# A change to a kernel

A Trainium2 kernel in raw Bass. Each change is traced through the code before it is run; then its result is given, and at the end why.

## The inputs

From the reference program:

~~~python
D_MODEL = 1024
BATCH = 1
SEQ = 256
DEPTH = 1
RWKV_WIDTH = D_MODEL // 2
RWKV_HEAD = 64
RWKV_HEADS = RWKV_WIDTH // RWKV_HEAD
DECAY_RANK = 64
AAA_RANK = 64
GATE_RANK = 128
RWKV_SPLITS = (RWKV_WIDTH, 2 * RWKV_WIDTH, 3 * RWKV_WIDTH,
               3 * RWKV_WIDTH + DECAY_RANK, 3 * RWKV_WIDTH + DECAY_RANK + AAA_RANK)
N_RWKV_COLS = 3 * RWKV_WIDTH + DECAY_RANK + AAA_RANK + GATE_RANK
LNX_EPS = 64e-5
S5_WIDTH = D_MODEL // 2
S5_GROUP = 16
S5_GROUPS = S5_WIDTH // S5_GROUP
S5_STATE = 64
STEP_MIN = 1e-3
STEP_MAX = 1e-1
N_IN_COLS = N_RWKV_COLS + S5_WIDTH + 2 * D_MODEL
D_FF = 256 * ((8 * D_MODEL // 3 + 255) // 256)
CONV_WIDTH = 3
NORM_EPS = 1e-6
DEPTH_2 = 2
CTX_LEN = 256
GRID_W = 64
GLA_HEADS = 4
GLA_KEY = D_MODEL // 2
GLA_VAL = D_MODEL
GLA_DK = GLA_KEY // GLA_HEADS
GLA_DV = GLA_VAL // GLA_HEADS
GLA_GATE_RANK = 16
GLA_TAU = 16.0
GLA_CHUNK = 64
MLA_HEADS = D_MODEL // 128
MLA_Q_RANK = 3 * D_MODEL // 8
MLA_KV_RANK = D_MODEL // 4
MLA_NOPE = 128
def setup_inputs(seed=0):
    out = dict(first_inputs(seed))
    for name, value in second_inputs(seed + 1).items():
        if name != "x":
            out[name + "_2"] = value
    return out
def setup_inputs(seed=0):
    import zlib
    import numpy as np
    out = dict(_drawn_inputs(seed))
    spreads = {}
    factors = {'b_gate': 8.0,
     'rwkv_w2': 8.0,
     'rwkv_lnx_b': 4.528,
     's5_a_re': 8.0,
     's5_b_glu': 8.0,
     'ffn_conv_b': 3.477,
     'ctx_2': 8.0,
     'c_ctx_2': 8.0,
     'b_ada_2': 6.305,
     'b_in_2': 8.0,
     'gla_wa_f_2': 8.0,
     'gla_ba_f_2': 44.443,
     'gla_wa_b_2': 8.0,
     'gla_ba_b_2': 33.67,
     'gla_norm_g_2': 8.0,
     'mla_q_norm_2': 8.0,
     'mla_kv_norm_2': 8.0,
     'mla_wuq_2': 8.0,
     'mla_wukv_2': 6.327,
     'mla_wo_2': 6.447,
     'conv_dw_2': 2.856,
     'conv_db_2': 8.0,
     'conv_ln_g_2': 35.404,
     'conv_ln_b_2': 64.0,
     'ffn_db_2': 8.0}
    for name, (base, spread) in spreads.items():
        noise = np.random.default_rng([zlib.crc32(name.encode()), seed]).standard_normal(out[name].shape)
        drawn = base * np.exp(spread * noise) if base else spread * noise
        out[name] = __import__('jax').numpy.asarray(drawn.astype(out[name].dtype))
    for name, factor in factors.items():
        out[name] = (out[name] * factor).astype(out[name].dtype)
    return out
~~~

## The kernel

This version passes the check below. Parts that the changes do not touch are left out, as marked.

~~~python
from contextlib import ExitStack
import numpy as np
import concourse.bass as bass
from concourse import mybir
P = 128
F32 = mybir.dt.float32
U32 = mybir.dt.uint32
ALU = mybir.AluOpType
ACT = mybir.ActivationFunctionType
AX_X = mybir.AxisListType.X
D = 1024
DT = D // P
TX = 256
# ... lines 14 to 25 left out
FT = FF1 // P
LAYERS = 2
# ... lines 28 to 34 left out
IN0 = dict(q=0, k=512, v=1024, r=2048, f=3072, b=3088, cq=3104, ckv=3488, kr=3744, ca=3808, cg=4832, gate=5856)
# ... lines 36 to 45 left out
RING = 6
WARM = 12
SLAB = 8
# ... lines 49 to 51 left out
def swapped(n):
    out = []
    for c in range(64):
        axis, half, f = c // 32, (c // 16) % 2, c % 16
# ... lines 56 to 67 left out
def shape_tables():
# ... lines 69 to 99 left out
    part = np.zeros((P, P))
    part[[64 * e + s for e in range(2) for s in swapped(64)], np.arange(P)] = 1
    return one, np.concatenate(mats + masks + [rope, twice.astype(np.float32), part.astype(np.float32)], 1)
ONE_NAMES = ["ident", "blk64", "low16 up16", "lowoff id64", "up64 upd64", "strips"]
# ... lines 104 to 149 left out
class Ffn:
    def __init__(self, tag, l, up, down, n, src, ready, z, zz, u, turns, down_turns, wsum, part):
        self.tag, self.l, self.up, self.down, self.hn, self.src, self.ready = tag, l, up, down, n // 2, src, ready
        self.z, self.zz, self.u, self.turns, self.down_turns, self.wsum, self.part = z, zz, u, turns, down_turns, wsum, part
    def key(self, m):
        return (self.tag, "up", m)
    def down_key(self, q):
        return (self.tag, "dn", q // len(DOWN), q % len(DOWN))
    def cols(self, c):
# ... lines 159 to 170 left out
        self.hn, self.wsum, self.part, self.seq = hn, wsum, part, seq
    def before(self, key, back=1):
# ... lines 173 to 176 left out
        self.sem, self.table, self.n = sem, table, 0
    def step(self, name=None):
        self.n += 1
        if name is not None:
            self.table[name] = (self.sem, self.n)
        return 1
def build(nc, t_in, out, known):
    table, stream, slab_last, job_of, slab_at = {}, [], {}, {}, {}
    ctx = ExitStack()
    with ctx:
        total = 53200
        sb = ctx.enter_context(nc.sbuf_tensor("sb", [P, total], F32))
        ps = ctx.enter_context(nc.psum_tensor("ps", [P, BANKS, 512], F32))
        sem = lambda n: ctx.enter_context(nc.semaphore(n))
        vector_steps, scalar_steps, pool_steps = sem("vector_steps"), sem("scalar_steps"), sem("pool_steps")
        tensor_jobs = sem("tensor_jobs")
        slab_loaded = [sem(f"slab_loaded{i}") for i in range(RING)]
        loaded = {n: sem("loaded_" + n) for n in ("x0", "x1", "par", "one", "rows1", "s5", "two0", "two1", "rowsl0", "rowsl1", "cond", "ctx")}
# ... lines 195 to 213 left out
        C = {n: one[:, i, :] for i, n in enumerate(ONE_NAMES)}
# ... lines 215 to 217 left out
        mod = alloc(LAYERS, 48, 2)
        X = alloc(DT, 512)
        eps_col = alloc(4)
        q_bias = alloc(LAYERS, 4)
        coef = alloc(LAYERS * 2, 2 * DT, 2)
        cond = alloc(DT, CONDW)
        base_top = top[0]
        def pc(key, i=0, n=1):
# ... lines 226 to 229 left out
        T, A, V, G = (Steps(x, table) for x in "TAVG")
        def step_of(step):
            if not known:
                return tensor_jobs, 1
            return names[known[step][0]], known[step][1]
        def at(step):
            return step_of(step)[1]
# ... lines 237 to 305 left out
        ffn1 = Ffn("f1", 0, "ffn_w_up", "ffn_w_down", TX, h, ("V", ("n3", "n", DT - 1)),
# ... lines 307 to 310 left out
        H = alloc(DT, 512)
# ... lines 312 to 328 left out
        S = alloc(2, GH, GDV)
# ... lines 330 to 339 left out
        Y = sb[:, b2_mark + 4864:b2_mark + 8960].rearrange("p (a b) -> p a b", b=512)
# ... lines 341 to 367 left out
        lnS = alloc(512)
        lnq = alloc(2, 512)
        gtc = alloc(DT, 512)
# ... lines 371 to 412 left out
        def open_job(key, hold=False):
            while jobs[0] % BANKS in held:
                jobs[0] += 1
            b = jobs[0] % BANKS
            jobs[0] += 1
            if hold:
                held.add(b)
            if b in bank_job:
                pe.wait_ge(*step_of(("free", bank_job[b])))
            bank_job[b] = key
            job_of[key] = b
            return ps[:, b, :]
        open_slabs = []
        def close_job(key):
            for s in open_slabs:
                slab_last[s] = ("job", key)
            open_slabs.clear()
            return T.step(("job", key))
# ... lines 431 to 435 left out
        def tile(name, l, r0, c):
            i = len(stream)
            stream.append((name, l, r0, c))
            s = i // SLAB
            if i % SLAB == 0:
                pe.wait_ge(slab_loaded[s % RING], 16 * (s // RING + 1))
            if i % SLAB == SLAB - 1:
                open_slabs.append(s)
            return ring[:, s % RING, i % SLAB, :]
        def tile4(name, l, r0, c):
# ... lines 446 to 450 left out
            first = tile(name, l, r0, c)
# ... lines 452 to 475 left out
        def v_block_sums(key, buf, free):
# ... lines 477 to 481 left out
            half = lambda s, q: ring[:, s % RING, 4 * q:4 * q + 4, :]
# ... lines 483 to 494 left out
            part_product(b, a11, src(0, 0), True).then_inc(tensor_jobs, T.step(("job", (key, "P1"))))
# ... lines 496 to 501 left out
            part_product(c, sums[0], turn(0), True).then_inc(tensor_jobs, T.step(("job", (key, "P5"))))
            pe.wait_ge(vector_steps, at(("S2", key)))
            pe.wait_ge(scalar_steps, at(("P1", key)))
            part_product(b, sums[1], turn(1), False).then_inc(tensor_jobs, T.step(("job", (key, "P6"))))
            a = open_job((key, "a"))[:, 0:hn]
            part_product(a, a12, src(1, 0), True).then_inc(tensor_jobs, T.step(("job", (key, "a"))))
            pe.wait_ge(vector_steps, at(("S3", key)))
            pe.wait_ge(scalar_steps, at(("P6", key)))
            part_product(b, a21, turn(2), False).then_inc(tensor_jobs, T.step(("job", (key, "P7"))))
            pe.wait_ge(vector_steps, at(("S4", key)))
            pe.wait_ge(scalar_steps, at(("P5", key)))
            part_product(c, sums[2], src(1, 1), False).then_inc(tensor_jobs, T.step(("job", (key, "c"))))
# ... lines 514 to 531 left out
            act.wait_ge(tensor_jobs, at(("job", (key, name))))
# ... lines 533 to 537 left out
            act.wait_ge(tensor_jobs, at(("job", (key, "b"))))
# ... lines 539 to 546 left out
            ve.wait_ge(tensor_jobs, at(("job", (key, "a"))))
# ... lines 548 to 551 left out
            ve.wait_ge(tensor_jobs, at(("job", (key, "c"))))
# ... lines 553 to 562 left out
        def t_pair(g, key, s, name, l, c1, c2, ready=None, first=False, product=part_product):
# ... lines 564 to 570 left out
            product(b, a11, src(0, 0), True).then_inc(tensor_jobs, T.step(("job", (key, "P1"))))
# ... lines 572 to 577 left out
            product(c, sums[0], turn(0), True).then_inc(tensor_jobs, T.step(("job", (key, "P5"))))
            pe.wait_ge(vector_steps, at(("S2", key)))
            pe.wait_ge(scalar_steps, at(("P1", key)))
            product(b, sums[1], turn(1), False).then_inc(tensor_jobs, T.step(("job", (key, "P6"))))
            a = open_job((key, "a"))[:, 0:hn]
            product(a, a12, src(1, 0), True).then_inc(tensor_jobs, T.step(("job", (key, "a"))))
            pe.wait_ge(vector_steps, at(("S3", key)))
            pe.wait_ge(scalar_steps, at(("P6", key)))
            product(b, a21, turn(2), False).then_inc(tensor_jobs, T.step(("job", (key, "P7"))))
            pe.wait_ge(vector_steps, at(("S4", key)))
            pe.wait_ge(scalar_steps, at(("P5", key)))
            product(c, sums[2], src(1, 1), False).then_inc(tensor_jobs, T.step(("job", (key, "c"))))
# ... lines 590 to 606 left out
        def a_pair_part(g, key, i, scale=1.0, bias=None):
            name, bk, read = UP_PARTS[i]
            old = g.before(key)
            act.wait_ge(tensor_jobs, at(("job", (key, name))))
# ... lines 611 to 619 left out
        def v_pair_parts(g, key, dst, scale=1.0, view=lambda x: x, then=None):
# ... lines 621 to 626 left out
                    ve.wait_ge(tensor_jobs, at(("job", (key, job))))
# ... lines 628 to 661 left out
                        ins.then_inc(tensor_jobs, T.step(("job", (f.tag, "dn", p, bk))))
# ... lines 663 to 677 left out
        def v_down_parts(f, p, dst, store=None, first_done=None):
            if p == 0:
                down_sums(f, 1)
            for q in (3 * p + 2, 3 * p + 3):
                if q < 12:
                    down_sums(f, q)
            got = {n_: ((f.tag, "dn", p, bk), x) for n_, bk, x in DOWN_BANKS}
            def ps_of(n_):
                key, x = got[n_]
                ve.wait_ge(tensor_jobs, at(("job", key)))
                return bank(key)[:, x * f.hn:(x + 1) * f.hn]
            def done(bk):
                table[("free", (f.tag, "dn", p, bk))] = ("V", V.n)
            def add(to, a, b):
                ve.wait_ge(vector_steps, V.n)
                ve.tensor_tensor(to, a, b, ALU.add).then_inc(vector_steps, V.step())
            def block(m, c, a, b, bk):
                add(dst(2 * p + m, c), a, b)
                table[(f.tag, "C", 2 * p + m, c)] = ("V", V.n)
                done(bk)
                if store is not None:
                    store(2 * p + m, c)
            p1, u = f.part[:, 0, :], f.part[:, 1, :]
            src = ps_of("P1")
            ve.wait_ge(vector_steps, V.n)
            ve.tensor_copy(p1, src).then_inc(vector_steps, V.step())
            block(0, 0, p1, ps_of("P2"), "A")
            add(u, p1, ps_of("P6"))
            add(p1, u, ps_of("P5"))
            block(0, 1, p1, ps_of("P3"), "C")
            if first_done is not None:
                first_done()
            add(u, u, ps_of("P7"))
            done("D")
            block(1, 1, u, ps_of("P5"), "B")
            block(1, 0, u, ps_of("P4"), "E")
            if p < 3:
                down_sums(f, 3 * p + 4)
        def project(key, name, l, ms, kt, rhs, n, ready=None):
            o = open_job(key)
            for i, c in enumerate(ms):
                for k in range(kt):
                    if ready is not None and i == 0:
                        pe.wait_ge(*step_of(ready(k)))
                    w = tile(name, l, k * P, c)
# ... lines 723 to 728 stand in the diff
                pe.wait_ge(*step_of(ready(k)))
                for j, (key, ms) in enumerate(jobs_):
                    for i, c in enumerate(ms):
                        w = tile(name, l, k * P, c)
                        ins = pe.matmul(o[j][:, i * n:(i + 1) * n], w, rhs(k), start=(k == 0 and i == 0), stop=(k == kt - 1), skip_group_check=True)
                        slab_done(ins, k == kt - 1)
                    if k == kt - 1:
                        ins.then_inc(tensor_jobs, T.step(("job", key)) if j < len(jobs_) - 1 else close_job(key))
        def bank(key):
            return ps[:, job_of[key], :]
        def ones_sum(key, src, kt, n, stat="ones"):
# ... lines 740 to 743 left out
        def a_norm(tag, src, ready=None):
            for k in range(DT):
                if ready is not None:
                    act.wait_ge(*step_of(ready(k)))
                act.activation(tmp8[:, k, :], src[:, k, :], ACT.Square).then_inc(scalar_steps, A.step((tag, "sq", k)))
            a_rstd(tag)
        def both_tables():
            act.add_instruction(mybir.InstLoadActFuncSet(name=nc.get_next_instruction_name(), engine=mybir.EngineType.Activation, act_func_set_id=LN_EXP_SET))
        def a_rstd(tag):
            both_tables()
            act.wait_ge(tensor_jobs, at(("job", (tag, "ms"))))
# ... lines 755 to 767 left out
        def v_norm(tag, src, dst, gain, resid=None):
# ... lines 769 to 778 left out
            ve.tensor_tensor(resid[:, k, :], resid[:, k, :], dst[:, k, :], ALU.add).then_inc(vector_steps, V.step((tag, "res", k)))
        def t_proj1(which, js):
            for j in js:
                c = (NRW if which == "u" else 0) + 2 * j * P
                project((which, j), "w_in", 0, [c, c + P], DT, lambda k: h[:, k, :], TX,
                        ready=(lambda k: ("n1", "n", k)) if (which, j) == ("u", 0) else None)
# ... lines 785 to 790 left out
                act.wait_ge(tensor_jobs, at(("job", (which, j))))
                act.copy(dst, bank((which, j)).rearrange("p (a b) -> p a b", b=TX)).then_inc(scalar_steps, A.step(("free", (which, j))))
        def a_gate1(j):
            act.wait_ge(tensor_jobs, at(("job", ("g", j))))
# ... lines 795 to 811 left out
                    act.wait_ge(tensor_jobs, at(("job", (n, j))))
# ... lines 813 to 816 left out
                act.wait_ge(tensor_jobs, at(("job", ("zg", j))))
# ... lines 818 to 829 left out
            act.wait_ge(tensor_jobs, at(("job", ("ss", 1))))
# ... lines 831 to 881 left out
                ve.wait_ge(tensor_jobs, at(("job", ("ss", j))))
# ... lines 883 to 911 left out
                ve.wait_ge(tensor_jobs, at(("job", ("bo", j))))
# ... lines 913 to 932 left out
                    act.wait_ge(tensor_jobs, at(("job", ("tr", n, tt))))
# ... lines 934 to 937 left out
        CHAIN = [("N2", "NdT", "Nd", "A"), ("N2T", "Nd", "NdT", "A"), ("Y", "N2", "Y", "V+"), ("N4", "N2T", "N2", "A"),
# ... lines 939 to 960 left out
                    ve.wait_ge(tensor_jobs, at(("job", ("gr", n, e))))
# ... lines 962 to 992 left out
        def a_chain(s, e):
            res, lh, rh, who = CHAIN[s]
            act.wait_ge(tensor_jobs, at(("job", ("ch", s, e))))
            act.copy(flat(mats(e, res)), bank(("ch", s, e))).then_inc(scalar_steps, A.step(("free", ("ch", s, e))))
            table[("m", s, e)] = table[("free", ("ch", s, e))]
        def v_chain(s, e):
            res, lh, rh, who = CHAIN[s]
            ve.wait_ge(tensor_jobs, at(("job", ("ch", s, e))))
# ... lines 1001 to 1003 left out
                ve.tensor_tensor(flat(mats(e, res)), flat(mats(e, res)), o, ALU.add).then_inc(vector_steps, V.step(("free", ("ch", s, e))))
# ... lines 1005 to 1038 left out
                act.wait_ge(tensor_jobs, at(("job", ("w", e))))
# ... lines 1040 to 1043 left out
                act.wait_ge(tensor_jobs, at(("job", ("tat", q))))
# ... lines 1045 to 1049 left out
                act.wait_ge(tensor_jobs, at(("job", ("u0", e))))
# ... lines 1051 to 1056 left out
        def t_serial():
            pe.wait_ge(scalar_steps, at(("free", ("u0", 1))))
            for c in range(4):
# ... lines 1060 to 1080 left out
                if c:
                    for m in range(RT):
                        pe.matmul(o[:, m * 64:(m + 1) * 64], ST[:, c, m, :], r4["Rt"][:, m, c * 64:(c + 1) * 64], start=(m == 0), stop=False,
                                  skip_group_check=True)
                for m in range(RT):
                    u = 4 * tt + m
                    for e, out_ in enumerate(HALVES):
                        y_ = o[out_, m * 64:(m + 1) * 64]
                        pe.matmul(y_, tm["v"][rows, tt, hcols(2 * m + e)], mats(e, "rk")[rows, u, :], start=(c == 0 and m == 0), stop=False,
                                  skip_group_check=True)
                    for e, out_ in enumerate(HALVES):
                        y_ = o[out_, m * 64:(m + 1) * 64]
                        ins = pe.matmul(y_, solved(c)[:, hcols(2 * m + e)], mats(e, "rb")[rows, u, :], start=False, stop=True,
                                        skip_group_check=True)
# ... lines 1095 to 1103 left out
                    ve.wait_ge(tensor_jobs, at(("job", ("us", c))))
# ... lines 1105 to 1107 left out
                    ve.wait_ge(tensor_jobs, at(("job", ("su", c))))
# ... lines 1109 to 1119 left out
                act.wait_ge(tensor_jobs, at(("job", ("y", c))))
# ... lines 1121 to 1125 left out
                act.wait_ge(tensor_jobs, at(("job", ("yv", j))))
# ... lines 1127 to 1143 left out
                ve.wait_ge(tensor_jobs, at(("job", ("ym", j))))
# ... lines 1145 to 1282 left out
                act.wait_ge(tensor_jobs, at(("job", ("bt", g))))
# ... lines 1284 to 1289 left out
            ve.wait_ge(tensor_jobs, at(("job", ("bu", s))))
# ... lines 1291 to 1293 left out
            ve.tensor_tensor(fwd2, bu, sin, ALU.mult).then_inc(vector_steps, V.step(("free", ("bu", s))))
# ... lines 1295 to 1303 left out
                ve.wait_ge(tensor_jobs, at(("job", ("ys", s // 4 - 1))))
# ... lines 1305 to 1318 left out
            ve.wait_ge(tensor_jobs, at(("job", ("ys", m))))
# ... lines 1320 to 1332 left out
                act.wait_ge(tensor_jobs, at(("job", ("gl", j))))
# ... lines 1334 to 1342 left out
        def t_merge1():
# ... lines 1344 to 1348 left out
            for j in range(4):
                project(("wo", j), "w_out", 0, [2 * j * P, (2 * j + 1) * P], DT, lambda k: mixin[:, k, :], TX,
                        ready=(lambda k: ("mi", k // 2)) if j == 0 else None)
# ... lines 1352 to 1364 left out
                ve.wait_ge(tensor_jobs, at(("job", ("bs", j))))
# ... lines 1366 to 1370 left out
                ve.wait_ge(tensor_jobs, at(("job", ("br", j))))
# ... lines 1372 to 1376 left out
            act.wait_ge(tensor_jobs, at(("job", (job, j))))
# ... lines 1378 to 1385 left out
        def t_ffn1():
            for m in range(FT):
                if m:
                    t_up_blocks(ffn1, m)
                else:
                    project(("up", m), "ffn_w_up", 0, [m * P, (FT + m) * P], DT, lambda k: h[:, k, :], TX,
                            ready=lambda k: ("n3", "n", k))
# ... lines 1393 to 1403 left out
        def a_ffn1():
            act.wait_ge(tensor_jobs, at(("job", ("up", 0))))
# ... lines 1406 to 1410 left out
            for m in range(1, FT):
                a_up_part(ffn1, m, 0)
                if m >= 2:
                    a_center1(m - 1)
                for i in range(1, 4):
                    a_up_part(ffn1, m, i)
                a_gelu1(m - 1)
                a_up_close(ffn1, m)
                if m == ADA_OUT:
                    a_ada(0)
            a_center1(FT - 1)
# ... lines 1422 to 1427 stand in the diff
            a_rstd("n4")
        def a_center1(m):
            e = m % 2
            if m >= 2:
                act.wait_ge(vector_steps, at(("cv", m - 2)))
            if m:
                act.wait_ge(vector_steps, at(("C12", ffn1.key(m))))
                act.wait_ge(scalar_steps, at(("free", (ffn1.key(m), "b"))))
            for g in range(2):
                act.activation(zb[e][:, g, :], zf[e][:, g, 2:TX + 2], ACT.Identity, bias=pc("conv_b", g * FT + m),
# ... lines 1438 to 1477 left out
        def t_ada(l, j):
# ... lines 1479 to 1482 left out
            for k in range(DT):
                w = tile4("w_ada_2", l, k * P, j * 512)
                q = 32 * (k % 4)
                ins = pe.matmul(o[q:q + 32, :], cond[:, k, c0:c0 + 32], w, start=(j == 0 and k < 4), stop=(j == ADA - 1 and k >= 4),
                                skip_group_check=True)
# ... lines 1488 to 1504 left out
        def v_ada_tr(l):
            ve.wait_ge(tensor_jobs, at(("job", ("adt", l))))
            for i in range(4):
                m_ = mod[:, l].rearrange("p (j i) c -> p j i c", i=4)[:, :, i, :]
                b = pc(("b_ada", l), 0, 48).rearrange("p (j i) -> p j i", i=4)[:, :, i:i + 1].to_broadcast([P, ADA, 2])
                ve.tensor_tensor(m_, bank(("adt", l))[:, 2 * ADA * i:2 * ADA * (i + 1)].rearrange("p (j c) -> p j c", c=2), b,
                                 ALU.add).then_inc(vector_steps, V.step(("free", ("adt", l))))
            ve.wait_ge(vector_steps, V.n)
# ... lines 1513 to 1518 stand in the diff
                act.wait_ge(*step_of(ready(k)))
                for c in range(n // TX):
                    act.activation(H[:, k, c * TX:(c + 1) * TX], X[:, k, c * TX:(c + 1) * TX], ACT.Identity,
                                   bias=mod[:, l, 3 * part * DT + k, c:c + 1],
                                   scale=mod[:, l, (3 * part + 1) * DT + k, c:c + 1]).then_inc(scalar_steps, A.step(("H", l, part, k)))
# ... lines 1524 to 1530 stand in the diff
            for m in range(0, 4, 2):
                if n == 512:
                    t_pair(g, ("qp", l, m), s, "w_in_2", l, IN0["q"] + m * P, IN0["q"] + (m + 1) * P)
                else:
                    for e in range(2):
                        project(("q", l, m + e), "w_in_2", l, [IN0["q"] + (m + e) * P], DT, hr(n), n)
                if m == 0:
                    t_gate2(l, "c")
            for j in range(4):
                t_pair(g, ("vp", l, j), s, "w_in_2", l, IN0["v"] + 2 * j * P, IN0["v"] + (2 * j + 1) * P, product=turned_product)
        def token_pairs(a):
            return a.rearrange("p (a b) -> p a b", b=P)
        def a_gla_in(l, n):
            g = in_pairs[l]
            for m in range(2):
# ... lines 1546 to 1548 left out
                act.activation(kT[:, m, :], bank(("k", l, m)), ACT.Identity, bias=pc(("b_in", l, "k"), m)).then_inc(scalar_steps, A.step(("free", ("k", l, m))))
# ... lines 1550 to 1553 left out
            act.activation(kT[:, 3, 0:TX], bank((key, "b"))[:, 0:TX], ACT.Identity, bias=b[1]).then_inc(scalar_steps, A.step(("free", (key, "b"))))
# ... lines 1555 to 1576 left out
        def v_gla_in(l, n):
# ... lines 1578 to 1602 left out
            for j in range(4):
# ... lines 1604 to 1608 left out
                cols = slice(2 * j * P, (2 * j + 2) * P)
# ... lines 1610 to 1638 left out
        def a_gate2_steps(l, ph, parts):
            w = 2048 // parts
            def step(i):
                cols = gate_tmp(ph)[:, i * w:(i + 1) * w]
                if i == 0:
                    both_tables()
                act.wait_ge(scalar_steps, A.n)
                act.activation(cols, cols, ACT.Exp, scale=-1.0).then_inc(scalar_steps, A.step())
                act.wait_ge(scalar_steps, A.n)
                act.activation(cols, cols, ACT.Ln, bias=eps_col[:, 2:3]).then_inc(scalar_steps, A.step(("lsg", l, ph)))
# ... lines 1649 to 1905 left out
        def v_gla_S(l, u, ph, i, d, tt):
            if needs(l, ph, i)[1]:
# ... lines 1908 to 1914 left out
                nxt = ("c", 1) if (ph, i) == ("c", 0) else (("x", 0) if (ph, i) == ("c", 1) else ("x", 1))
# ... lines 1916 to 1988 left out
        def a_branch_0(l, n):
# ... lines 1990 to 1996 left out
            for key in g.seq:
                kind, _, m = key
# ... lines 1999 to 2016 left out
        def v_branch_0(l, n):
            g, hn = out_pairs[l], n // 2
            for i, key in enumerate(g.seq):
# ... lines 2020 to 2022 left out
                kind, _, m = key
# ... lines 2024 to 2050 left out
        def v_branch_c(l, n):
# ... lines 2052 to 2057 left out
            for i, m in enumerate((2, 4, 6)):
                pair_sums(g, i + 1)
                key = ("cp", l, m)
                def gated(e, c):
                    cols = slice(c * hn, (c + 1) * hn)
# ... lines 2063 to 2462 left out
        def t_branch_c(l, n):
# ... lines 2464 to 2471 left out
            for m in range(2):
                project(("br2", l, 2, m), "conv_wo_2", l, [m * P], DT, lambda k: acc(k)[:, 0:n], n,
                        ready=(lambda k: ("csilu", l, k)) if m == 0 else None)
# ... lines 2475 to 2514 left out
        def v_ln_sqsum(tag, n, k):
            ve.wait_ge(scalar_steps, at((tag, "sq", k)))
            ve.wait_ge(vector_steps, V.n)
            ve.tensor_tensor(lnS[:, 0:n], lnS[:, 0:n], lnq[:, k % 2, 0:n], ALU.add).then_inc(vector_steps, V.step((tag, "sqread", k)))
            table[(tag, "sqsum")] = table[(tag, "sqread", k)]
        def a_ln_rs(tag, n):
            both_tables()
            act.wait_ge(tensor_jobs, at(("job", (tag, "var"))))
            act.activation(lnS[:, 0:n], bank((tag, "var"))[:, 0:n], ACT.Ln, bias=eps_col[:, 0:1], scale=1.0 / D).then_inc(scalar_steps, A.step(("free", (tag, "var"))))
            act.wait_ge(scalar_steps, A.n)
            act.activation(lnS[:, 0:n], lnS[:, 0:n], ACT.Exp, scale=-0.5).then_inc(scalar_steps, A.step((tag, "rs")))
        def v_ln(tag, buf, n):
            ve.wait_ge(vector_steps, V.n)
            ve.wait_ge(tensor_jobs, at(("job", (tag, "mean"))))
            for k in range(DT):
                ve.scalar_tensor_tensor(out=buf(k)[:, 0:n], in0=bank((tag, "mean"))[:, 0:n], scalar=-1.0 / D, in1=buf(k)[:, 0:n],
                                                op0=ALU.mult, op1=ALU.add).then_inc(vector_steps, V.step((tag, "cen", k)))
                if k >= 3:
                    v_ln_sqsum(tag, n, k - 2)
            table[("free", (tag, "mean"))] = table[(tag, "cen", DT - 1)]
            for k in (DT - 2, DT - 1):
                v_ln_sqsum(tag, n, k)
            ve.wait_ge(scalar_steps, at((tag, "rs")))
            for k in range(DT):
                ve.tensor_tensor(buf(k)[:, 0:n], buf(k)[:, 0:n], lnS[:, 0:n], ALU.mult).then_inc(vector_steps, V.step((tag, "nrm", k)))
            ve.wait_ge(vector_steps, V.n)
        def t_ln_pivot(tag, n):
# ... lines 2542 to 2548 stand in the diff
            pe.wait_ge(vector_steps, at((tag, "sqsum")))
            ov = open_job((tag, "var"))
            pe.matmul(ov[:, 0:n], C["ones"], lnq[:, 0, 0:n], start=True, stop=False, skip_group_check=True)
            if fill is not None:
                fill()
            pe.wait_ge(vector_steps, at((tag, "cen", DT - 1)))
            pe.matmul(o[:, 0:n], C["ones"], X[:, DT - 1, 0:n], start=False, stop=True, skip_group_check=True).then_inc(
                tensor_jobs, T.step(("job", (tag, "delta"))))
            pe.wait_ge(scalar_steps, at((tag, "sq", DT - 1)))
            pe.matmul(ov[:, 0:n], C["ones"], gtc[:, DT - 1, 0:n], start=False, stop=True, skip_group_check=True).then_inc(
                tensor_jobs, close_job((tag, "var")))
        def a_ln_squares(tag, n, ks):
            for k in ks:
# ... lines 2562 to 2567 stand in the diff
            act.activation(lnq[:, 1, 0:n], bank((tag, "delta"))[:, 0:n], ACT.Square, scale=1.0 / D).then_inc(scalar_steps, A.step((tag, "delta2")))
            act.wait_ge(vector_steps, at((tag, "var")))
            act.activation(lnS[:, 0:n], lnq[:, 1, 0:n], ACT.Ln, bias=eps_col[:, 0:1]).then_inc(scalar_steps, A.step())
            act.wait_ge(scalar_steps, A.n)
            act.activation(lnS[:, 0:n], lnS[:, 0:n], ACT.Exp, scale=-0.5).then_inc(scalar_steps, A.step((tag, "rs")))
            if nxt is None:
                return
            a = coef[:, 2 * nxt[0] + nxt[1]]
            for k in range(DT):
                act.wait_ge(vector_steps, at((tag, "nrm", k)))
                for c in range(n // TX):
                    cols = slice(c * TX, (c + 1) * TX)
                    act.activation(H[:, k, cols], X[:, k, cols], ACT.Identity, bias=a[:, DT + k, c:c + 1],
                                   scale=a[:, k, c:c + 1]).then_inc(scalar_steps, A.step(("H", *nxt, k)))
        def v_coef(l, part, gain, beta):
# ... lines 2583 to 2585 left out
            ve.tensor_tensor(a[:, 0:DT, :], up, by(gain), ALU.mult).then_inc(vector_steps, V.step())
            ve.tensor_tensor(a[:, DT:2 * DT, :], up, by(beta), ALU.mult).then_inc(vector_steps, V.step())
            ve.wait_ge(vector_steps, V.n)
            ve.tensor_tensor(a[:, DT:2 * DT, :], a[:, DT:2 * DT, :], mod[:, l, 3 * part * DT:(3 * part + 1) * DT, :], ALU.add).then_inc(vector_steps, V.step(("coef", l, part)))
        def part_of(gate):
            return gate // 3
        def v_ln_close(l, n, jobname, gate, tag, gain, beta, nxt):
            paired = jobname == "wo2"
# ... lines 2594 to 2601 left out
            def out_pair(m, first_done=None):
                key = ("wp", l, m)
                col = lambda c: c if n == 512 else 0
                def resid(e, c):
                    ve.wait_ge(vector_steps, V.n)
                    x = X[:, m + e, c * hn:(c + 1) * hn]
                    ve.scalar_tensor_tensor(out=x, in0=gct[:, e, c * hn:(c + 1) * hn], scalar=mod[:, l, gate * DT + m + e, col(c):col(c) + 1],
                                            in1=x, op0=ALU.mult, op1=ALU.add).then_inc(vector_steps, V.step())
                v_pair_parts(g, key, lambda e, c: gct[:, e, c * hn:(c + 1) * hn], then=resid)
                if first_done is not None:
                    first_done()
                ve.wait_ge(tensor_jobs, at(("job", (key, "b"))))
                x = X[:, m + 1, 0:hn]
                ve.scalar_tensor_tensor(out=x, in0=bank((key, "b"))[:, 0:hn], scalar=mod[:, l, gate * DT + m + 1, 0:1],
                                        in1=x, op0=ALU.mult, op1=ALU.add).then_inc(vector_steps, V.step(("free", (key, "b"))))
# ... lines 2617 to 2624 left out
            def centred(k):
                table[(tag, "cen", k)] = ("V", V.n)
            def off_mean(k):
                ve.scalar_tensor_tensor(out=X[:, k, 0:n], in0=bank((tag, "delta"))[:, 0:n], scalar=-1.0 / D, in1=X[:, k, 0:n],
                                                op0=ALU.mult, op1=ALU.add).then_inc(vector_steps, V.step((tag, "off", k)))
# ... lines 2630 to 2632 left out
            def block_resid(m, c):
                ve.wait_ge(vector_steps, V.n)
                w = n // TX
                gain_ = mod[:, l, gate * DT + m, c if w == 2 else 0:(c if w == 2 else 0) + 1]
                x = X[:, m, f.cols(c)]
                ve.scalar_tensor_tensor(out=x, in0=f.part[:, 2, :], scalar=gain_, in1=x, op0=ALU.mult, op1=ALU.add).then_inc(vector_steps, V.step())
            for m in range(DT - 2):
# ... lines 2640 to 2643 left out
                elif not blocked:
                    v_resid(l, n, jobname, gate, m)
                elif m % 2 == 0:
                    v_down_parts(f, m // 2, lambda m, c: f.part[:, 2, :], block_resid)
                if m < PIVOT:
                    v_ln_sum(tag, Xk, n, m)
            ve.wait_ge(tensor_jobs, at(("job", (tag, "pivot"))))
            ve.wait_ge(vector_steps, V.n)
            for k in range(DT):
# ... lines 2653 to 2667 stand in the diff
                centred(DT - 1)
                sum_squares((DT - 2,))
            elif paired:
                sum_squares(range(1, DT - 2))
                out_pair(DT - 2, first_done=close_sixth)
                centred(DT - 1)
                sum_squares((DT - 2,))
            else:
# ... lines 2676 to 2680 left out
            ve.wait_ge(tensor_jobs, at(("job", (tag, "delta"))))
            ve.wait_ge(scalar_steps, at((tag, "delta2")))
            off_mean(0)
            ve.wait_ge(tensor_jobs, at(("job", (tag, "var"))))
            ve.scalar_tensor_tensor(out=lnq[:, 1, 0:n], in0=bank((tag, "var"))[:, 0:n], scalar=1.0 / D, in1=lnq[:, 1, 0:n],
                                            op0=ALU.mult, op1=ALU.subtract).then_inc(vector_steps, V.step((tag, "var")))
# ... lines 2687 to 2689 left out
            ve.wait_ge(scalar_steps, at((tag, "rs")))
            for k in range(DT):
                ve.wait_ge(vector_steps, at((tag, "off", k)))
                ve.tensor_tensor(X[:, k, 0:n], X[:, k, 0:n], lnS[:, 0:n], ALU.mult).then_inc(vector_steps, V.step((tag, "nrm", k)))
# ... lines 2694 to 2697 left out
            for k in range(DT - 1 if nxt is None else 0, DT):
                if nxt is not None:
                    ve.wait_ge(scalar_steps, at(("H", *nxt, k)))
                v_affine(tag, Xk, n, gain, beta, k)
            ve.wait_ge(vector_steps, V.n)
        def v_affine(tag, buf, n, gain, beta, k):
            ve.wait_ge(vector_steps, at((tag, "nrm", k)))
            ve.tensor_scalar(buf(k)[:, 0:n], buf(k)[:, 0:n], pc(gain, k), pc(beta, k), ALU.mult, ALU.add).then_inc(vector_steps, V.step((tag, "out", k)))
        def Xk(k):
            return X[:, k, :]
        def t_wout(l, n):
            for m in range(2):
                project(("wo2", l, m), "w_out_2", l, [m * P], DT, lambda k: Y[:, k, 0:n], n,
                        ready=(lambda k: ("Y", l, 2, k)) if m == 0 else None)
# ... lines 2712 to 2715 left out
        def v_resid(l, n, jobname, gate, m):
            ve.wait_ge(tensor_jobs, at(("job", (jobname, l, m))))
            for c in range(n // TX):
                ve.scalar_tensor_tensor(out=X[:, m, c * TX:(c + 1) * TX], in0=bank((jobname, l, m))[:, c * TX:(c + 1) * TX],
                                                scalar=mod[:, l, gate * DT + m, c:c + 1], in1=X[:, m, c * TX:(c + 1) * TX],
                                                op0=ALU.mult, op1=ALU.add).then_inc(vector_steps, V.step(("free", (jobname, l, m)) if c == n // TX - 1 else None))
        def t_ffn2(l, n):
            H_ready = lambda k: ("H", l, 1, k)
            blocked = "l%d" % l in BLOCKED
# ... lines 2725 to 2730 stand in the diff
                elif n == TX:
                    project(("fu", l, m), "ffn_wup_2", l, [m * P, (FT + m) * P], DT, hr(n), n)
                else:
                    for g in range(2):
                        project(("fu", l, m, g), "ffn_wup_2", l, [(g * FT + m) * P], DT, hr(n), n)
                if l == 0 and m == ADA_OUT_2 + 1:
                    t_ada_tr(1)
            if blocked:
# ... lines 2739 to 2743 left out
            for m in range(DT):
                project(("fd", l, m), "ffn_wdown_2", l, [m * P], FT, lambda k: u2[:, k, 0:n], n,
                        ready=(lambda k: ("u2", l, k)) if m == 0 else None)
# ... lines 2747 to 2849 left out
        def _(tensor):
# ... lines 2851 to 2905 left out
        def _(scalar):
# ... lines 2907 to 2910 left out
            act.wait_ge(loaded["par"], at("loaded_par"))
# ... lines 2912 to 2923 left out
                if CHAIN[s][3] == "A":
                    for e in range(2):
                        a_chain(s, e)
            a_apply()
            a_y()
            a_merge1()
            a_norm("n3", xT, ready=lambda k: ("n2", "res", k))
            a_ffn1()
# ... lines 2932 to 2939 stand in the diff
                a_branch_0(l, n)
                a_mla(l, n)
                a_branch(l, n, 1, gtm, first=2)
                a_branch_c(l, n)
                for m in (2, 4, 6):
                    for i in range(4):
                        a_pair_part(mix_pairs[l], ("wp", l, m), i)
                        if m == 6 and i in (1, 2):
                            a_ln_squares(("l1", l), n, range(3 * i - 3, 3 * i))
# ... lines 2949 to 2952 left out
        def _(vector):
            nonlocal ve
            ve = vector
            ve.memset(C["ones"], 1.0).then_inc(vector_steps, V.step("ones"))
            ve.memset(eps_col[:, 0:1], EPS).then_inc(vector_steps, V.step())
            ve.memset(eps_col[:, 1:2], LNX_EPS).then_inc(vector_steps, V.step())
            ve.memset(eps_col[:, 2:3], 1.0).then_inc(vector_steps, V.step("consts"))
            ve.memset(pj[:, :, 0:1], 0.0).then_inc(vector_steps, V.step("zero_pj"))
            ve.wait_ge(loaded["par"], at("loaded_par"))
            ve.wait_ge(loaded["x0"], at("loaded_x0"))
            ve.wait_ge(loaded["x1"], at("loaded_x1"))
# ... lines 2964 to 3010 left out
        def _(gpsimd):
# ... lines 3012 to 3032 left out
        def _(sp):
# ... lines 3034 to 3115 left out
def kernel(**inputs):
# ... lines 3117 to 3119 left out
    _, stream, table = make(new, {}, 1024)
    nc, stream, _ = make(new, table, len(stream) // SLAB)
# ... lines 3122 to 3125 left out
~~~

## The check

Each version is built for the chip and then run in the instruction-level simulator with its race detector on. The run must end, and the outputs must be finite and agree with the reference within bounds. A version can fail by a data race, a semaphore race, a deadlock, NaN or inf, wrong values, a read of memory that it has not written, or a refusal by the build. The simulator fills memory that was never written with NaN and refuses most reads of bytes that still belong to an earlier tile. The race detector takes semaphore waits and drains, with what follows from them, as order. Queue order serves between TensorE's matmuls and transposes, except in the row-tile case below; on another engine it does not order a compute instruction's write after an earlier compute instruction's read, whatever the distance. It also counts as data races, when nothing orders them, two engines on one PSUM bank and 32-partition quadrant, reads included; two matmuls from different row tiles of one tiling mode into one bank and quadrant; and two Pool instructions in which different Q7 cores both read or both write the same 16 partitions, the cores being counted from each operand's start partition. A wait on an engine's compute instruction covers its earlier compute instructions. Most reads of SBUF or PSUM bytes last written under another tensor's name are refused, padding included.

## Change 1, to the kernel above

~~~diff
--- before.py
+++ after.py
@@ -723,6 +723,17 @@
                     ins = pe.matmul(o[:, i * n:(i + 1) * n], w, rhs(k), start=(k == 0), stop=(k == kt - 1))
                     slab_done(ins, i == len(ms) - 1 and k == kt - 1)
             ins.then_inc(tensor_jobs, close_job(key))
+        def project_halves(jobs_, name, l, ready):
+            o = [open_job(key) for key, _ in jobs_]
+            w = [[tile(name, l, k * P, c) for _, c in jobs_] for k in range(DT)]
+            for c in (1, 0):
+                cols = slice(c * TX, (c + 1) * TX)
+                for k in range(DT):
+                    pe.wait_ge(*step_of(ready(k, c)))
+                    for j, (key, _) in enumerate(jobs_):
+                        ins = pe.matmul(o[j][:, cols], w[k][j], H[:, k, cols], start=(k == 0), stop=(k == DT - 1), skip_group_check=True)
+                        if k == DT - 1 and c == 0:
+                            ins.then_inc(tensor_jobs, T.step(("job", key)) if j < len(jobs_) - 1 else close_job(key))
         def project_across(jobs_, name, l, kt, rhs, n, ready):
             o = [open_job(key) for key, _ in jobs_]
             for k in range(kt):
@@ -1422,6 +1433,9 @@
             a_gelu1(FT - 1)
             act.wait_ge(tensor_jobs, at(("job", ("n3", "ms"))))
             for m in range(DT):
+                if m == DT - 2:
+                    act.wait_ge(tensor_jobs, at(("job", (ffn1.key(FT - 1), "b"))))
+                    a_mod_half(1, range(4))
                 for c in range(2):
                     act.wait_ge(vector_steps, at(("f1", "C", m, c)))
                 act.activation(tmp8[:, m, :], mixed[:, m, :], ACT.Square).then_inc(scalar_steps, A.step(("n4", "sq", m)))
@@ -1513,6 +1527,14 @@
             for part in range(2):
                 a0 = (3 * part + 1) * DT
                 ve.tensor_scalar(mod[:, l, a0:a0 + DT, :], mod[:, l, a0:a0 + DT, :], 1.0, None, ALU.add).then_inc(vector_steps, V.step(("mod", l)))
+        def a_mod_half(c, ks):
+            act.wait_ge(vector_steps, at(("mod", 0)))
+            act.wait_ge(loaded["ctx"], at("loaded_ctx"))
+            cols = slice(c * TX, (c + 1) * TX)
+            for k in ks:
+                act.activation(H[:, k, cols], X[:, k, cols], ACT.Identity, bias=mod[:, 0, k, c:c + 1],
+                               scale=mod[:, 0, DT + k, c:c + 1]).then_inc(scalar_steps, A.step(("Hc", 0, 0, k, c)))
+                table[("H", 0, 0, k)] = table[("Hc", 0, 0, k, c)]
         def a_mod(l, part, n, ready):
             act.wait_ge(vector_steps, at(("mod", l)))
             for k in range(DT):
@@ -1524,7 +1546,10 @@
         def hr(n):
             return lambda k: H[:, k, 0:n]
         def t_gla_in(l, n):
-            project_across([(("k", l, m), [IN0["k"] + m * P]) for m in range(2)], "w_in_2", l, DT, hr(512), 512, lambda k: ("H", l, 0, k))
+            if True:
+                project_halves([(("k", l, m), IN0["k"] + m * P) for m in range(2)], "w_in_2", l, lambda k, c: ("Hc", l, 0, k, c))
+            else:
+                project_across([(("k", l, m), [IN0["k"] + m * P]) for m in range(2)], "w_in_2", l, DT, hr(512), 512, lambda k: ("H", l, 0, k))
             g, s = in_pairs[l], in_src[l]
             t_pair(g, ("kp", l, 2), s, "w_in_2", l, IN0["k"] + 2 * P, IN0["k"] + 3 * P, first=True)
             project(("lr", l), "w_in_2", l, ["lr"], DT, hr(512), 512)
@@ -2542,7 +2567,58 @@
             pe.wait_ge(vector_steps, at((tag, "sum")))
             o = open_job((tag, "pivot"))
             pe.matmul(o[:, 0:n], C["ones"], lnS[:, 0:n], start=True, stop=True).then_inc(tensor_jobs, close_job((tag, "pivot")))
+        def t_ln_close_halves(tag, fill):
+            o, ov = open_job((tag, "delta")), open_job((tag, "var"))
+            for c in (1, 0):
+                cols = slice(c * TX, (c + 1) * TX)
+                pe.wait_ge(vector_steps, at((tag, "rest", c)))
+                pe.matmul(o[:, cols], C["ones"], lnS[:, cols], start=True, stop=False, skip_group_check=True)
+                pe.matmul(o[:, cols], C["ones"], X[:, DT - 1, cols], start=False, stop=True, skip_group_check=True).then_inc(
+                    tensor_jobs, T.step(("job", (tag, "delta", c))))
+                pe.wait_ge(vector_steps, at((tag, "sqsum", c)))
+                pe.wait_ge(scalar_steps, at((tag, "sq", DT - 1, c)))
+                pe.matmul(ov[:, cols], C["ones"], lnq[:, 0, cols], start=True, stop=False, skip_group_check=True)
+                ins = pe.matmul(ov[:, cols], C["ones"], gtc[:, DT - 1, cols], start=False, stop=True, skip_group_check=True)
+                ins.then_inc(tensor_jobs, T.step(("job", (tag, "var", c))) if c else close_job((tag, "var", c)))
+                if c and fill is not None:
+                    fill()
+        def a_ln_close_halves(tag, nxt, ks):
+            a_ln_squares(tag, 512, [k for k in ks if k < DT - 2])
+            half = lambda c: slice(c * TX, (c + 1) * TX)
+            a = coef[:, 2 * nxt[0] + nxt[1]]
+            def square(k, c):
+                act.wait_ge(vector_steps, at((tag, "cen", k, c)))
+                act.activation(gtc[:, k, half(c)], X[:, k, half(c)], ACT.Square).then_inc(scalar_steps, A.step((tag, "sq", k, c)))
+            def delta2(c):
+                act.wait_ge(tensor_jobs, at(("job", (tag, "delta", c))))
+                act.activation(lnq[:, 1, half(c)], bank((tag, "delta"))[:, half(c)], ACT.Square, scale=1.0 / D).then_inc(scalar_steps, A.step((tag, "delta2", c)))
+            def root(c):
+                act.wait_ge(vector_steps, at((tag, "var", c)))
+                act.activation(lnS[:, half(c)], lnq[:, 1, half(c)], ACT.Ln, bias=eps_col[:, 0:1]).then_inc(scalar_steps, A.step())
+                act.wait_ge(scalar_steps, A.n)
+                act.activation(lnS[:, half(c)], lnS[:, half(c)], ACT.Exp, scale=-0.5).then_inc(scalar_steps, A.step((tag, "rs", c)))
+            def modulate(k, c):
+                act.wait_ge(vector_steps, at((tag, "nrm", k, c)))
+                act.activation(H[:, k, half(c)], X[:, k, half(c)], ACT.Identity, bias=a[:, DT + k, c:c + 1],
+                               scale=a[:, k, c:c + 1]).then_inc(scalar_steps, A.step(("Hc", *nxt, k, c)))
+                table[("H", *nxt, k)] = table[("Hc", *nxt, k, c)]
+            square(DT - 2, 1)
+            square(DT - 2, 0)
+            square(DT - 1, 1)
+            both_tables()
+            delta2(1)
+            square(DT - 1, 0)
+            root(1)
+            delta2(0)
+            for k in range(DT):
+                modulate(k, 1)
+                if k == 3:
+                    root(0)
+            for k in range(DT):
+                modulate(k, 0)
         def t_ln_close(tag, n, fill=None):
+            if n == 512:
+                return t_ln_close_halves(tag, fill)
             pe.wait_ge(vector_steps, at((tag, "rest")))
             o = open_job((tag, "delta"))
             pe.matmul(o[:, 0:n], C["ones"], lnS[:, 0:n], start=True, stop=False, skip_group_check=True)
@@ -2562,6 +2638,8 @@
                 act.wait_ge(vector_steps, at((tag, "cen", k)))
                 act.activation(gtc[:, k, 0:n], X[:, k, 0:n], ACT.Square).then_inc(scalar_steps, A.step((tag, "sq", k)))
         def a_ln_close(tag, n, nxt, ks=range(DT)):
+            if n == 512:
+                return a_ln_close_halves(tag, nxt, ks)
             a_ln_squares(tag, n, ks)
             both_tables()
             act.wait_ge(tensor_jobs, at(("job", (tag, "delta"))))
@@ -2653,15 +2731,75 @@
                 off_pivot(k)
             ve.wait_ge(vector_steps, V.n)
             ve.tensor_tensor(lnS[:, 0:n], X[:, 4, 0:n], X[:, 5, 0:n], ALU.add).then_inc(vector_steps, V.step())
-            def close_sixth():
-                centred(DT - 2)
-                ve.wait_ge(vector_steps, V.n)
-                ve.tensor_tensor(lnS[:, 0:n], lnS[:, 0:n], X[:, DT - 2, 0:n], ALU.add).then_inc(vector_steps, V.step((tag, "rest")))
             def sum_squares(ks):
                 for k in ks:
                     ve.wait_ge(scalar_steps, at((tag, "sq", k)))
                     ve.wait_ge(vector_steps, V.n)
                     ve.tensor_tensor(lnq[:, 0, 0:n], gtc[:, 0, 0:n] if k == 1 else lnq[:, 0, 0:n], gtc[:, k, 0:n], ALU.add).then_inc(vector_steps, V.step((tag, "sqsum")))
+            half = lambda c: slice(c * TX, (c + 1) * TX)
+            def rest_half(c):
+                ve.wait_ge(vector_steps, V.n)
+                table[(tag, "cen", DT - 1, c)] = ("V", V.n)
+                ve.tensor_tensor(lnS[:, half(c)], lnS[:, half(c)], X[:, DT - 2, half(c)], ALU.add).then_inc(vector_steps, V.step((tag, "rest", c)))
+                ve.wait_ge(scalar_steps, at((tag, "sq", DT - 2, c)))
+                ve.tensor_tensor(lnq[:, 0, half(c)], lnq[:, 0, half(c)], gtc[:, DT - 2, half(c)], ALU.add).then_inc(vector_steps, V.step((tag, "sqsum", c)))
+            def sixth_halves():
+                for c in range(2):
+                    table[(tag, "cen", DT - 2, c)] = ("V", V.n)
+            def resid_halves(m, c):
+                block_resid(m, c)
+                if (m, c) == (DT - 1, 1):
+                    rest_half(1)
+            def off_half(k, c):
+                ve.scalar_tensor_tensor(out=X[:, k, half(c)], in0=bank((tag, "delta"))[:, half(c)], scalar=-1.0 / D, in1=X[:, k, half(c)],
+                                        op0=ALU.mult, op1=ALU.add).then_inc(vector_steps, V.step((tag, "off", k, c)))
+                table[("free", (tag, "delta"))] = table[(tag, "off", k, c)]
+            def var_half(c):
+                ve.wait_ge(scalar_steps, at((tag, "delta2", c)))
+                ve.wait_ge(tensor_jobs, at(("job", (tag, "var", c))))
+                ve.scalar_tensor_tensor(out=lnq[:, 1, half(c)], in0=bank((tag, "var"))[:, half(c)], scalar=1.0 / D, in1=lnq[:, 1, half(c)],
+                                        op0=ALU.mult, op1=ALU.subtract).then_inc(vector_steps, V.step((tag, "var", c)))
+                table[("free", (tag, "var"))] = table[(tag, "var", c)]
+            def norm_half(c, beside=None):
+                for k in range(DT):
+                    ve.wait_ge(scalar_steps, at((tag, "rs", c)))
+                    ve.wait_ge(vector_steps, at((tag, "off", k, c)))
+                    ve.tensor_tensor(X[:, k, half(c)], X[:, k, half(c)], lnS[:, half(c)], ALU.mult).then_inc(vector_steps, V.step((tag, "nrm", k, c)))
+                    if k + 3 < DT:
+                        off_half(k + 3, c)
+                    if k == 1 and beside is not None:
+                        beside()
+                table[(tag, "nrm", DT - 1)] = table[(tag, "nrm", DT - 1, c)]
+            if n == 512:
+                sum_squares(range(1, DT - 2))
+                if paired:
+                    def first():
+                        sixth_halves()
+                        rest_half(1)
+                    out_pair(DT - 2, first_done=first)
+                else:
+                    v_down_parts(f, DT // 2 - 1, lambda m, c: f.part[:, 2, :], resid_halves, first_done=sixth_halves)
+                rest_half(0)
+                ve.wait_ge(tensor_jobs, at(("job", (tag, "delta", 1))))
+                off_half(0, 1)
+                var_half(1)
+                off_half(1, 1)
+                off_half(2, 1)
+                norm_half(1, lambda: var_half(0))
+                ve.wait_ge(tensor_jobs, at(("job", (tag, "delta", 0))))
+                for k in range(3):
+                    off_half(k, 0)
+                norm_half(0)
+                for k in range(DT):
+                    ve.wait_ge(scalar_steps, at(("Hc", *nxt, k, 0)))
+                    table[(tag, "nrm", k)] = table[(tag, "nrm", k, 0)]
+                    v_affine(tag, Xk, n, gain, beta, k)
+                ve.wait_ge(vector_steps, V.n)
+                return
+            def close_sixth():
+                centred(DT - 2)
+                ve.wait_ge(vector_steps, V.n)
+                ve.tensor_tensor(lnS[:, 0:n], lnS[:, 0:n], X[:, DT - 2, 0:n], ALU.add).then_inc(vector_steps, V.step((tag, "rest")))
             if blocked:
                 sum_squares(range(1, DT - 2))
                 v_down_parts(f, DT // 2 - 1, lambda m, c: f.part[:, 2, :], block_resid, first_done=close_sixth)
@@ -2725,6 +2863,8 @@
             for m in range(FT):
                 if blocked and m:
                     t_up_blocks(ffn2[l], m)
+                elif m == 0 and n == 512:
+                    project_halves([(("fu", l, m, g), (g * FT + m) * P) for g in range(2)], "ffn_wup_2", l, lambda k, c: ("Hc", l, 1, k, c))
                 elif m == 0:
                     project_across([(("fu", l, m), [m * P, (FT + m) * P])] if n == TX else [(("fu", l, m, g), [(g * FT + m) * P]) for g in range(2)],
                                    "ffn_wup_2", l, DT, hr(n), n, H_ready)
@@ -2932,8 +3072,10 @@
             for l in range(LAYERS):
                 n = 512 if l == 0 else TX
                 if l == 0:
-                    act.wait_ge(loaded["ctx"], at("loaded_ctx"))
-                    a_mod(l, 0, 512, lambda k: ("n4", "res", k))
+                    a_mod_half(1, range(4, DT))
+                    for k in range(DT):
+                        act.wait_ge(vector_steps, at(("n4", "res", k)))
+                        a_mod_half(0, (k,))
                 a_gla_in(l, n)
                 a_gla(l)
                 a_gla_out(l, n)
~~~

### Trace

1. The hunks, in order.
- `project_halves`: opens two banks, takes 16 weight tiles first, and multiplies column half 1, then half 0.
- `a_ffn1`: at `m == DT - 2` waits for the last up job and writes `H[:, 0:4, 256:512]`.
- `a_mod_half`: layer 0 modulation by halves, steps `("Hc", 0, 0, k, c)`.
- `t_gla_in`: calls `project_halves` under `if True:` for every `l`.
- `t_ln_close_halves`: banks `delta` and `var`, each filled and signalled per half.
- `a_ln_close_halves`: squares, `delta2`, `root`, `modulate` per half.
- `t_ln_close`, `a_ln_close`: branch on `n == 512`.
- `v_ln_close`: half versions of rest, off, var and norm. `close_sixth` moves down.
- `t_ffn2`: `project_halves` for `m == 0 and n == 512`.
- Scalar program: `a_mod` for layer 0 is replaced by `a_mod_half`.

2. Does every step name that is waited on have a producer? The second build looks names up in `known`.
- `("Hc", 0, 0, k, c)`: c = 1 comes from `range(4)` and `range(4, DT)`, c = 0 from the `(k,)` loop.
- `("Hc", 0, 1, k, c)`: the first norm of layer 0 has n = 512, so `modulate` defines it.
- `("Hc", 1, 0, k, c)`: layer 1's `t_gla_in` read `hr(512)` with ready `("H", 1, 0, k)` before the change. The scalar program calls `a_mod` only for `l == 0`, so that step came from layer 0's second `a_ln_close`, with n = 512. `modulate` defines it with `nxt = (1, 0)`.
- `(tag, "cen", DT - 2, c)` comes from `sixth_halves`, and `(tag, "cen", DT - 1, c)` from `rest_half`.
- Lines 2640 to 2643, 2687 to 2689, 2694 to 2697 and 2949 to 2952 are left out. No printed line leaves a name undefined.

3. Ring and flags in `project_halves`. It takes 16 tiles, which span 2 or 3 slabs of a ring of 6. `tile` issues the `slab_loaded` waits before any matmul. `close_job` sits on the last matmul (c = 0, k = 7, j = 1) and releases `open_slabs`, so no finished slab is refilled early. The `start=True` for c = 0 clears the written-bits of the bank, but the c = 1 group has already ended at k = 7. The Trainium skill, page "PSUM — Partial Sum Buffer", says the first-matmul flag clears bits and leaves data in place. Both job steps fall in the c = 0 pass, so the readers come after all writes to each bank. This place is closed by `k == DT - 1 and c == 0`.

4. Can the halves deadlock? The paired norm is traced here.
- Vector `first()` runs `sixth_halves`, then `rest_half(1)`, which waits on `sq(6, 1)`.
- Scalar `square(6, 1)` waits on `cen(6, 1)`, already reached.
- TensorE waits on `rest(1)`, `sqsum(1)`, `sq(7, 1)`, then `rest(0)`.
- Vector `rest_half(0)` waits on `sq(6, 0)`, which Scalar issues second.
- Scalar `delta2(1)` needs job `delta, 1`. `square(7, 0)` needs `cen(7, 0)`. `root(1)` needs `var(1)`, which needs `delta2(1)`.
- Vector `var_half(0)` at k = 1 of `norm_half(1)` needs `delta2(0)`. Scalar issues that after `root(1)` and before any `modulate`.
- `root(0)` follows `modulate(3, 1)` and needs `var(0)`, issued before `nrm(2, 1)`.

Each wait has a producer that does not depend on it. `t_ln_close_halves` opens both banks at its head and waits on their earlier users. Those users depend on left-out job order.

5. The `delta` bank now serves two halves. One bank holds 512 fp32, so columns 0:256 and 256:512 share the bank and all four quadrants. The accesses:
- TensorE writes `o[:, 256:512]` and signals `("delta", 1)`.
- Scalar: `act.wait_ge(tensor_jobs, at(("job", (tag, "delta", c))))`, then reads `bank((tag, "delta"))[:, half(1)]`.
- Vector: `ve.wait_ge(tensor_jobs, at(("job", (tag, "delta", 1))))`, then `off_half(0, 1)` reads the same bank.
- TensorE writes `o[:, 0:256]` after `pe.wait_ge(vector_steps, at((tag, "rest", 0)))`.

6. Is `off_half(0, 1)` ordered with `delta2(1)`? The old code had `ve.wait_ge(scalar_steps, at((tag, "delta2")))` before `off_mean(0)`. In the new path that wait is inside `var_half(1)`, one instruction later. The last Scalar step that Vector has waited on is `sq(6, 0)` in `rest_half(0)`, which precedes `delta2(1)`. In the other direction, Scalar's last Vector wait before `delta2(1)` is `cen(7, 1)`, which precedes `off_half(0, 1)`. Job `delta, 1` follows only `rest(1)`. Two engines read one bank and quadrant with no order between them. The same skill page says read against read collides as well, and the check counts this as a data race.

7. Is TensorE's c = 0 write to `o` ordered with the half 1 readers? Before it TensorE has waited on `rest(1)`, `sqsum(1)`, `sq(7, 1)` and `rest(0)`, plus whatever `fill` waits on, which is left out.
- `sq(7, 1)` precedes `delta2(1)` on Scalar.
- `rest(0)` precedes `off_half(0, 1)` on Vector.
- Neither reader waits on `("delta", 0)`.

So the write to columns 0:256 is unordered with both reads of columns 256:512 in the same bank.

8. The `var` bank. TensorE's c = 0 write follows `sqsum(0)` and `sq(7, 0)`. `var_half(1)` waits on `delta2(1)` and job `var, 1` only, and it comes after `sqsum(0)` on Vector. No printed wait orders the write to `ov[:, 0:256]` with the read of `ov[:, 256:512]`, a further bank conflict. Also, `delta2(0)` on Scalar follows `root(1)`, hence `var(1)`, but not `off_half(1, 1)` or `off_half(2, 1)`, which read the same `delta` bank.

9. The remaining places.
- `rest_half(1)` in the paired path records `cen(7, 1)` inside `first_done`. `out_pair` later writes only `X[:, m + 1, 0:hn]`, so half 1 of row 7 is final if `resid(1, 1)` ran in `v_pair_parts`, which is mostly left out.
- In the blocked path `block(1, 1, ...)` precedes `block(1, 0, ...)`, so `resid_halves` fires after row 7, half 1. Whether `f.cols(1)` equals 256:512 is left out.
- `root(1)` overwrites `lnS[:, half(1)]` after `var(1)`, which follows job `var, 1` and therefore the matmul that read it.
- The early write of `H[:, 0:4, 256:512]` waits on the last up job. Which first-stage buffers share those bytes is left out.
- `project_halves` omits `slab_done`, whose body is left out.

10. Weighing. The names resolve on the printed lines and no wait cycle appears. The unordered accesses in steps 6 and 8 are missing waits, so they hold on every schedule. Step 7 holds unless the unseen `fill` supplies the waits. They are first met at the first norm of layer 0, where n = 512. The early `H` write could fail sooner, but it is only possible and rests on unseen lines, and it would most likely be a race too. The forecast is a data race on the `delta` PSUM bank.

Verdict before the run: it fails with a data race (chance of passing: 3 in 100).

### Result

The version failed with a data race.

~~~text
PsumBankConflict: PSUM bank conflict (core 0): Activation READ(ps) and the earlier DVE READ(ps) both use PSUM bank 2, partitions 0-31, and nothing orders them: the earlier instruction is DVE instruction #1918 and engine Activation is only synchronized with DVE instructions through #1913.
Prior Instruction I-19509 : DVE TensorScalarPtr wait:S[tensor_jobs]>=823 out=[dt.float32@sb_set+9016:[[53200, 128], [1, 256]]] in=[dt.float32@ps_set+1280:[[4096, 128], [1, 256]], -0.0009765625, dt.float32@sb_set+9016:[[53200, 128], [1, 256]]] op0=AluOpType.mult reverse0=False op1=AluOpType.add reverse1=False apply_transpose=False is_tensor_scalar_addr=False is_scalar_tensor_tensor=True is_tensor_tensor_scan=False negate_second_output=False  update:S[vector_steps]++1
Current Instruction I-13903 : ACT Activation wait:S[tensor_jobs]>=823 out=[dt.float32@sb_set+34180:[[53200, 128], [1, 256]]] in=[dt.float32@ps_set+1280:[[4096, 128], [1, 256]], 0, 0.0009765625, 0] func=ActivationFunctionType.Square  update:S[scalar_steps]++1
~~~

## Trying a fix

Steps 5 to 8 found this. Step 6 is the message: ps_set+1280 is 2*512+256, half 1 of bank 2; `off_half(0, 1)` is DVE #1918 and `delta2(1)` knows DVE only through #1913. The repair needs that wait, and order or separate banks for steps 7 and 8.

~~~diff
--- before.py
+++ after.py
@@ -2569,18 +2569,22 @@
             pe.matmul(o[:, 0:n], C["ones"], lnS[:, 0:n], start=True, stop=True).then_inc(tensor_jobs, close_job((tag, "pivot")))
         def t_ln_close_halves(tag, fill):
-            o, ov = open_job((tag, "delta")), open_job((tag, "var"))
+            o, ov = {1: open_job((tag, "delta", 1))}, open_job((tag, "var"))
             for c in (1, 0):
                 cols = slice(c * TX, (c + 1) * TX)
                 pe.wait_ge(vector_steps, at((tag, "rest", c)))
-                pe.matmul(o[:, cols], C["ones"], lnS[:, cols], start=True, stop=False, skip_group_check=True)
-                pe.matmul(o[:, cols], C["ones"], X[:, DT - 1, cols], start=False, stop=True, skip_group_check=True).then_inc(
+                pe.matmul(o[c][:, cols], C["ones"], lnS[:, cols], start=True, stop=False, skip_group_check=True)
+                pe.matmul(o[c][:, cols], C["ones"], X[:, DT - 1, cols], start=False, stop=True, skip_group_check=True).then_inc(
                     tensor_jobs, T.step(("job", (tag, "delta", c))))
                 pe.wait_ge(vector_steps, at((tag, "sqsum", c)))
                 pe.wait_ge(scalar_steps, at((tag, "sq", DT - 1, c)))
+                if not c:
+                    pe.wait_ge(vector_steps, at((tag, "var", 1)))
                 pe.matmul(ov[:, cols], C["ones"], lnq[:, 0, cols], start=True, stop=False, skip_group_check=True)
                 ins = pe.matmul(ov[:, cols], C["ones"], gtc[:, DT - 1, cols], start=False, stop=True, skip_group_check=True)
                 ins.then_inc(tensor_jobs, T.step(("job", (tag, "var", c))) if c else close_job((tag, "var", c)))
-                if c and fill is not None:
-                    fill()
+                if c:
+                    o[0] = open_job((tag, "delta", 0))
+                    if fill is not None:
+                        fill()
         def a_ln_close_halves(tag, nxt, ks):
             a_ln_squares(tag, 512, [k for k in ks if k < DT - 2])
@@ -2592,5 +2596,5 @@
             def delta2(c):
                 act.wait_ge(tensor_jobs, at(("job", (tag, "delta", c))))
-                act.activation(lnq[:, 1, half(c)], bank((tag, "delta"))[:, half(c)], ACT.Square, scale=1.0 / D).then_inc(scalar_steps, A.step((tag, "delta2", c)))
+                act.activation(lnq[:, 1, half(c)], bank((tag, "delta", c))[:, half(c)], ACT.Square, scale=1.0 / D).then_inc(scalar_steps, A.step((tag, "delta2", c)))
             def root(c):
                 act.wait_ge(vector_steps, at((tag, "var", c)))
@@ -2752,7 +2756,7 @@
                     rest_half(1)
             def off_half(k, c):
-                ve.scalar_tensor_tensor(out=X[:, k, half(c)], in0=bank((tag, "delta"))[:, half(c)], scalar=-1.0 / D, in1=X[:, k, half(c)],
+                ve.scalar_tensor_tensor(out=X[:, k, half(c)], in0=bank((tag, "delta", c))[:, half(c)], scalar=-1.0 / D, in1=X[:, k, half(c)],
                                         op0=ALU.mult, op1=ALU.add).then_inc(vector_steps, V.step((tag, "off", k, c)))
-                table[("free", (tag, "delta"))] = table[(tag, "off", k, c)]
+                table[("free", (tag, "delta", c))] = table[(tag, "off", k, c)]
             def var_half(c):
                 ve.wait_ge(scalar_steps, at((tag, "delta2", c)))
@@ -2782,4 +2786,5 @@
                 rest_half(0)
                 ve.wait_ge(tensor_jobs, at(("job", (tag, "delta", 1))))
+                ve.wait_ge(scalar_steps, at((tag, "delta2", 1)))
                 off_half(0, 1)
                 var_half(1)
~~~

The new Vector wait orders the two reads of half 1. Each `delta` half has its own bank, and `var_half(0)` already puts `delta2(0)` before `off_half(0, 0)`. TensorE refills `var` only after `var_half(1)`, which needs nothing later from TensorE. The third bank shifts later jobs; a long unseen `fill` could deadlock on it. The early release of `H` by half 1 may hide another race on left-out lines. A pass is more likely than not. Chance of passing: 66 in 100.

The patched version passed the check.

The pass confirms a cure in the simulator, on its schedule; the patched version was not run on a chip. The added Vector wait orders the reported reads, and the half-wise `delta` banks remove steps 7's and 8's conflicts there. The price is one more bank and, on TensorE, half 0's `var` matmuls held until `var_half(1)`. The run did not test the hunks one by one. The feared deadlock over `fill`, a guess at left-out lines, did not show.

## Why change 1 failed

The rule comes from the check and from the Trainium skill, page "PSUM — Partial Sum Buffer": two engines on one bank and quadrant at the same time collide even when both read, which raises an error and mostly returns wrong data. The check counts such a pair wherever nothing orders it. Before the change `ve.wait_ge(scalar_steps, at((tag, "delta2")))` stood before `off_mean(0)`, and one job covered all columns of `delta`. On a chip the two reads could collide whenever they overlap in time; that was not run here.

The trace in hindsight. Step 6 decided it and named the displaced wait. Step 10 goes too far in one point: it lets step 8 hold without the reserve it makes for step 7, although the half 0 `var` matmuls of step 8 also come after the unseen `fill`. Step 8's pair of `delta2(0)` against `off_half(1, 1)` and `off_half(2, 1)` needs the same reserve, because `delta2(0)` waits on the job `("delta", 0)`, which TensorE signals after `fill`.

The conflicts of steps 7 and 8 were not reported in the failing run. In the patched version each half of `delta` has its own job and bank, while `var` stays one bank whose second half waits for the first half's reader.

Steps 2, 4, 7 and 9 left points open on left-out lines: name producers, job order, `fill`, `resid(1, 1)` in `v_pair_parts`, `f.cols`, `slab_done` and the bytes under `H`. The build succeeded, so the names resolve. The patch leaves `project_halves` and the early `H` write alone, and the simulator pass raised nothing against them. That settles nothing about the chip.

To carry over. When a PSUM result is split into column halves and its consumers are reordered, list every engine that touches each bank, reads included, and find the waits that order each pair of accesses by two engines in one quadrant. Check that a wait folded into a helper still comes before the first access it used to guard.
